# A change to a kernel

A Trainium2 kernel in Tile. Each change is traced through the code before it is run; then its result is given, and at the end why.

## The inputs

From the reference program:

~~~python
D_MODEL = 1024
BATCH = 1
SEQ = 512
DEPTH = 1
GRID_W = 64
CTX_LEN = 256
N_MIX_GROUPS = 4
D_GROUP = D_MODEL // N_MIX_GROUPS
D_MIX = N_MIX_GROUPS * D_GROUP
A_HEADS = 4
A_QK = 32
A_V = D_GROUP // A_HEADS
Q_BLOCK = 128
ROPE_BASE = 10000.0
B_HEADS = 4
B_DIM = D_GROUP // B_HEADS
WIN_R = 8
WIN_C = 16
POOL_SIZES = (2, 4, 8, 16)
POOL_CH = D_GROUP // len(POOL_SIZES)
HY_CH = D_GROUP
HY_ORDER = 2
HY_SHORT = 3
HY_BANDS = 16
HY_EMB = 1 + 2 * HY_BANDS
HY_HIDDEN = 64
HY_SIN_FREQ = 1.0
HY_MIN_DECAY = math.log(1e-2) / 1.5
HY_MAX_DECAY = math.log(1e-2) / 0.3
D_IN = 2 * A_HEADS * 2 * A_QK + A_HEADS * A_V + 3 * B_HEADS * B_DIM + D_GROUP + (HY_ORDER + 1) * HY_CH
N_EXPERTS = 16
N_EXPERT_GROUPS = 4
TOPK_GROUPS = 1
TOP_K = 2
D_EXPERT = 512
EPS = 1e-6
kernel_name = 'hybrid_diffusion_parallel_heads_moe'
F32 = jnp.float32
_drawn_inputs = setup_inputs
def setup_inputs(seed: int = 0) -> dict:
    key = jax.random.key(seed)
    ks = iter(jax.random.split(key, 40))
    def nrm(shape, s):
        return s * jax.random.normal(next(ks), shape, F32)
    return {
        'x': nrm((BATCH, SEQ, D_MODEL), 1.0),
        'c': nrm((BATCH, D_MODEL), 1.0),
        'ctx': nrm((BATCH, CTX_LEN, D_MODEL), 1.0),
        'c_ctx': nrm((D_MODEL,), 1.0),
        'norm1_g': 1.0 + nrm((DEPTH, D_MODEL), 0.1),
        'norm2_g': 1.0 + nrm((DEPTH, D_MODEL), 0.1),
        'ada_w': nrm((DEPTH, D_MODEL, 6 * D_MODEL), 0.5 * D_MODEL ** -0.5),
        'ada_b': nrm((DEPTH, 6 * D_MODEL), 0.02),
        'w_in': nrm((DEPTH, D_MODEL, D_IN), D_MODEL ** -0.5),
        'w_out': nrm((DEPTH, D_MIX, D_MODEL), D_MIX ** -0.5),
        'a_lambda': nrm((DEPTH, 4, A_QK), 0.1),
        'a_subln_g': 1.0 + nrm((DEPTH, A_V), 0.1),
        'b_rpb': nrm((DEPTH, B_HEADS, 2 * WIN_R - 1, 2 * WIN_C - 1), 0.1),
        'pool_w': nrm((DEPTH, len(POOL_SIZES), POOL_CH, POOL_CH), POOL_CH ** -0.5),
        'pool_scale': 1.0 + nrm((DEPTH, D_GROUP), 0.1),
        'hy_short_w': nrm((DEPTH, HY_SHORT, (HY_ORDER + 1) * HY_CH), 0.5),
        'hy_short_b': nrm((DEPTH, (HY_ORDER + 1) * HY_CH), 0.02),
        'hy_f_w1': nrm((DEPTH, HY_EMB, HY_HIDDEN), HY_EMB ** -0.5),
        'hy_f_b1': nrm((DEPTH, HY_HIDDEN), 0.1),
        'hy_f_w2': nrm((DEPTH, HY_HIDDEN, HY_HIDDEN), HY_HIDDEN ** -0.5),
        'hy_f_b2': nrm((DEPTH, HY_HIDDEN), 0.1),
        'hy_f_w3': nrm((DEPTH, HY_HIDDEN, HY_ORDER * 2 * HY_CH), HY_HIDDEN ** -0.5),
        'hy_f_b3': nrm((DEPTH, HY_ORDER * 2 * HY_CH), 0.1),
        'hy_skip': nrm((DEPTH, HY_ORDER, HY_CH), 0.5),
        'router_w': nrm((D_MODEL, N_EXPERTS), D_MODEL ** -0.5),
        'router_b': nrm((N_EXPERTS,), 0.01),
        'moe_w1': nrm((DEPTH, N_EXPERTS, D_MODEL, D_EXPERT), D_MODEL ** -0.5),
        'moe_w3': nrm((DEPTH, N_EXPERTS, D_MODEL, D_EXPERT), D_MODEL ** -0.5),
        'moe_w2': nrm((DEPTH, N_EXPERTS, D_EXPERT, D_MODEL), D_EXPERT ** -0.5),
        'final_g': 1.0 + nrm((D_MODEL,), 0.1),
    }
def setup_inputs(seed=0):
    import zlib
    import numpy as np
    out = dict(_drawn_inputs(seed))
    spreads = {}
    factors = {'a_lambda': 8.0, 'b_rpb': 32.416, 'a_subln_g': 3.203, 'pool_scale': 3.227}
    for name, (base, spread) in spreads.items():
        noise = np.random.default_rng([zlib.crc32(name.encode()), seed]).standard_normal(out[name].shape)
        drawn = base * np.exp(spread * noise) if base else spread * noise
        out[name] = jnp.asarray(drawn.astype(out[name].dtype))
    for name, factor in factors.items():
        out[name] = (out[name] * factor).astype(out[name].dtype)
    return out
~~~

## The kernel

This version passes the check below. Parts that the changes do not touch are left out, as marked.

~~~python
import math
from contextlib import ExitStack
import concourse.bass as bass
import concourse.tile as tile
from concourse import mybir
from concourse._compat import with_exitstack
F32 = mybir.dt.float32
F32R = mybir.dt.float32r
I32 = mybir.dt.int32
AF = mybir.ActivationFunctionType
ALU = mybir.AluOpType
AX = mybir.AxisListType
PSUM = bass.MemoryType.PSUM
DRAM = bass.MemoryType.DRAM
S = 512
# ... lines 16 to 30 left out
C_ID, C_ROT, C_BONE, C_ONES, C_LT = 0, 128, 256, 384, 512
# ... lines 32 to 41 left out
def tile_hybrid_block(ctx, tc, ins, out):
    nc = tc.nc
    V, A, G, T, SY = nc.vector, nc.scalar, nc.gpsimd, nc.tensor, nc.sync
# ... lines 45 to 50 left out
    def classes(pool, *sizes):
        def get(shape, dt, name, bufs=None):
            n = 4 * math.prod(shape[1:])
            for size, cnt in sizes:
                if n <= size:
                    return pool.tile(shape, dt, tag=f"c{size}", name=name, bufs=cnt)
            raise ValueError(name)
        return get
# ... lines 59 to 64 left out
        T.matmul(ps, a[0], b[0], start=start, stop=False)
        T.matmul(ps, a[0], b[1], start=False, stop=False)
        T.matmul(ps, a[1], b[0], start=False, stop=stop)
# ... lines 68 to 73 left out
    dr = ctx.enter_context(tc.tile_pool(name="dr", bufs=1, space=DRAM))
    NRAW, NWH = 2, 2
    class Weights:
        def __init__(self, srcs, ahead=2, tags=("raw",)):
            self.srcs, self.ahead, self.tags = srcs, ahead, tags
            self.raw, self.hi, self.ld, self.n = {}, {}, {}, 0
        def load(self, upto):
            for i in range(len(self.raw), min(upto, len(self.srcs))):
# ... lines 82 to 84 left out
                self.ld[i] = SY.dma_start(t, self.srcs[i][0])
                self.raw[i] = t
        def split(self, upto):
            for i in range(len(self.hi), min(upto, len(self.srcs))):
                self.load(i + 1)
                if not self.srcs[i][1]:
# ... lines 91 to 94 left out
                if len(self.srcs[i]) > 2:
                    self.srcs[i][2](self.raw[i])
                split(hi, lo, self.raw[i], self.srcs[i][1])
                self.hi[i] = [hi, lo]
        def next(self):
            self.n += 1
            return self.get(self.n - 1)
        def get(self, i):
            self.load(i + 1 + self.ahead)
            self.split(i + 1)
            if self.hi[i] is None:
                return self.raw[i]
            return self.hi[i]
    def behind(ins, first, sync=True):
        kind = mybir.DependencyClass.Sync if sync else mybir.DependencyClass.NoSync
        tc.add_manual_dep(ins.ins, first.ins.name, mybir.DependencyInfo(kind, mybir.DependencyReason.DATA),
# ... lines 111 to 127 left out
    SY.dma_start(cvec, ins["cc"])
    ca = cst.tile([128, NC_A], F32, name="ca")
    SY.dma_start(ca, ins["ca"])
    ident = ca[:, C_ID:C_ID + 128]
    rotp = ca[:, C_ROT:C_ROT + 128]
    bone = ca[:, C_BONE:C_BONE + 128]
    ones = ca[:, C_ONES:C_ONES + 128]
# ... lines 135 to 139 left out
    vec = cst.tile([128, ins["vec"].shape[1]], F32, name="vec")
    SY.dma_start(vec, ins["vec"])
# ... lines 142 to 147 left out
    G.dma_start(w1s, ins["hw1"])
    w2s = cst.tile([64, 66], F32, name="w2s")
    G.dma_start(w2s, ins["hw2"])
    epsb = cst.tile([128, 1], F32, name="epsb")
    V.memset(epsb, EPS)
    xd, cd = ins["x"], ins["ctx"]
# ... lines 154 to 161 left out
    rowd = dr.tile([4, 1024], F32, name="rowd")
# ... lines 163 to 166 left out
    def xbank(name, shape=(128, 512)):
        return psx.tile(list(shape), F32, tag="x", name=name, bufs=2)
    def jbank(name, shape=(128, 512)):
        return psx.tile(list(shape), F32, tag="j", name=name, bufs=2)
    def tbank(name, shape=(128, 512)):
        return pst.tile(list(shape), F32, tag="t", name=name, bufs=4)
    W1 = Weights([(ins["ada1"][c], None) for c in range(8)], ahead=5, tags=("raw", "wh", "wl"))
    htp, htp_s = open_pool("htp", "right")
    def hslot(i, shape, name):
        return htp.tile(shape, F32R, tag=f"h{i}", name=name, bufs=1)
# ... lines 177 to 179 left out
        A.activation(dst, ssq, AF.Sqrt, scale=1.0 / n, bias=epsb)
        V.reciprocal(dst, dst)
    def load_x(src, nt, first=None):
        xs = []
        for j in range(nt):
            t = t1.tile([128, 1024], F32, tag="xin", name="xin", bufs=6)
            d = SY.dma_start(t, src[j * 128:(j + 1) * 128, :])
            if first is not None:
                behind(d, first, False)
            xs.append(t)
# ... lines 190 to 203 left out
    SY.dma_start(zt, ins["zt"])
    w3s = fw([65, 1024], F32, "w3s")
    SY.dma_start(w3s, ins["hw3"])
    dec = fw([128, 4, 256], F32, "dec")
    SY.dma_start(dec, ins["dec"])
# ... lines 209 to 212 left out
    SY.dma_start(skp, ins["skip"].partition_broadcast(128))
    dftf = [[dftp.tile([128, 2, 4, 128], F32R, name=f"fwd{ft}{q}") for q in range(2)] for ft in range(2)]
    def sine(dst, p, bias):
        u = fw([64, 512], F32, "su")
        k = fw([64, 512], F32, "sk")
        V.tensor_scalar(u, p, bias, None, op0=ALU.add)
        V.tensor_scalar(k, u, TWO_PI_INV, MAGIC, op0=ALU.mult, op1=ALU.add)
        V.tensor_scalar(k, k, MAGIC, None, op0=ALU.subtract)
        V.scalar_tensor_tensor(u, k, -PI_A, u, op0=ALU.mult, op1=ALU.add)
        V.scalar_tensor_tensor(u, k, -PI_B, u, op0=ALU.mult, op1=ALU.add)
        V.scalar_tensor_tensor(u, k, -PI_C, u, op0=ALU.mult, op1=ALU.add)
        V.tensor_scalar(u, u, PI_MAX, -PI_MAX, op0=ALU.min, op1=ALU.max)
        A.activation(dst, u, AF.Sin)
    def filters():
        p = xbank("f1", (64, 512))
        T.matmul(p, w1s, zt, start=True, stop=True)
# ... lines 229 to 232 left out
        p = xbank("f2", (64, 512))
# ... lines 234 to 238 left out
        for n in range(2):
            hh = fw([128, 4, 2, 256], F32, "hh")
            sqs = fw([128, 2, 256], F32, "sqs")
            for j in range(4):
                p = xbank("f3")
                T.matmul(p, h2[:, j * 128:(j + 1) * 128], w3s[:, n * 512:(n + 1) * 512], start=True, stop=True)
                V.tensor_tensor(hh[:, j], p.rearrange("p (a c) -> p a c", a=2),
                                dec[:, j, None, :].to_broadcast([128, 2, 256]), op=ALU.mult)
# ... lines 247 to 250 left out
                if n == 0 and j in (1, 2):
                    for q in range(2):
                        behind(G.dma_start(dftf[j - 1][q], ins["dftf"][:, j - 1, q]), W1.ld[LD_D])
# ... lines 254 to 261 left out
            ss = xbank("ss", (128, 256))
            for dd in range(2):
                T.matmul(ss, ones, sqs[:, dd, :], start=(dd == 0), stop=(dd == 1))
# ... lines 265 to 268 left out
            for ft in range(2):
                fwd = dftf[ft]
                pk = []
                for m in range(4):
                    p = xbank("fk", (128, 256))
                    for st in range(2):
                        j = (m % 2) * 2 + st
                        mm3(p, [w[:, st, m, :] for w in fwd], [w[:, j] for w in hsp["s" if m < 2 else "d"]],
                            st == 0, st == 1)
                    if m % 2 == 0:
                        t2 = fw([128, 2, 256], F32, "fk")
                        pk.append(t2)
                    V.tensor_tensor(t2[:, m % 2], p, rn, op=ALU.mult)
                    if m == 0:
                        V.scalar_tensor_tensor(t2[:, 0], skp[:, n], 1.0 / 512.0, t2[:, 0], op0=ALU.mult, op1=ALU.add)
                    yield m % 2
                k = fw([128, 4, 256], F32, "kt")
                G.tensor_add(k[:, 0, :], pk[0][:, 0], pk[0][:, 1])
                G.tensor_add(k[:, 1, :], pk[1][:, 0], pk[1][:, 1])
                G.tensor_sub(k[:, 2, :], pk[0][:, 0], pk[0][:, 1])
                G.tensor_sub(k[:, 3, :], pk[1][:, 1], pk[1][:, 0])
# ... lines 290 to 295 stand in the diff
    sel = cst.tile([34, 2], F32, name="sel")
    V.memset(sel, 0.0)
    for q in (0, 32):
        V.tensor_copy(sel[q:q + 2], ident[q:q + 2, q:q + 2])
    adr = [t1.tile([34, 256], F32, name=f"adr{i}") for i in range(2)]
    for t in adr:
        V.memset(t, 0.0)
    def ada1():
        for c in range(8):
            wv = W1.next().rearrange("p (k n) -> p k n", k=8)
            p = jbank("ad", (34, 256))
            for k in range(8):
                q = k % 2 * 32
                T.matmul(p[q:q + 2], sl[:, k, :], wv[:, k, :], start=(k < 2), stop=(k >= 6))
            r = adr[c % 2]
# ... lines 311 to 315 left out
        V.tensor_tensor(md, pm, adab[:, :, None].to_broadcast([128, 16, 2]), op=ALU.add)
        V.tensor_scalar_add(m1, md[:, 8:16, :], 1.0)
        V.tensor_tensor(m1, m1, n1g[:, :, None].to_broadcast([128, 8, 2]), op=ALU.mult)
    def modulate(xs, vi):
        nt = len(xs)
        n = nt * 128
        for k in range(8):
            p = tbank("xt")
            for j in range(nt):
                T.transpose(p[:, j * 128:(j + 1) * 128], xs[j][:, k * 128:(k + 1) * 128], ident)
# ... lines 326 to 331 left out
            V.tensor_scalar(hf[:, :n], p[:, :n], m1[:, k, vi:vi + 1], md[:, k, vi:vi + 1], op0=ALU.mult, op1=ALU.add)
            (G if k % 2 else V).tensor_sub(lo, hf[:, :n], f(hi))
            yield
    flt = filters()
    def some(g, n):
        for _ in range(n):
            next(g, None)
    some(flt, 3)
    norm_x(xs_l)
    ad1 = ada1()
    some(ad1, 4)
    some(flt, 5)
    run(ad1)
    hT = [[hslot(q * 2 + i, [128, 4, 512], f"ht{q}{i}") for i in range(2)] for q in range(2)]
    hC = [hslot(4 + q, [128, 8, 256], f"hc{q}") for q in range(2)]
    xs_c = load_x(cd, 2, W1.ld[7])
    run(modulate(xs_l, 0))
    norm_x(xs_c)
# ... lines 350 to 378 stand in the diff
    for g, nx in zip(GS, GS[1:] + (None,)):
        if nx is not None:
            at[nx] = len(srcs)
            srcs.append((ins["w_in"][nx], G))
        ada_at[g] = [ada_seq.pop(0) for _ in range(ADA_N.get(g, 0))]
# ... lines 384 to 393 stand in the diff
            t = t.rearrange("p (k n) -> p k n", k=4)
            g = gb["g1"][:, None, half * 512:(half + 1) * 512].to_broadcast([128, 4, 512])
            V.tensor_tensor(t, t, g, op=ALU.mult)
        return go
    gb = {}
    srcs += [(ins["w_out"][half * 2 + kh], G, gate_w(half)) for kh in (1, 0) for half in range(2)]
    W2 = Weights(srcs)
    acc_of = {}
    fins = []
    def flush():
        while fins:
            ada_fin(*fins.pop())
    def mid(g, get):
        k = GS.index(g) + 1
# ... lines 408 to 419 stand in the diff
        return [t.rearrange("p (k n) -> p k n", k=8) for t in w]
    def proj_T(g, with_ctx, use, get=None):
        w = proj_w(g)
        for m in range(2):
            pl = jbank("pl")
            for k in range(8):
                mm3(pl, [t[:, k, m * 128:(m + 1) * 128] for t in w], [hT[q][k // 4][:, k % 4, :] for q in range(2)],
                    k == 0, k == 7)
                if k % 2 == 1:
                    yield
            pc = None
            if with_ctx:
                pc = jbank("pc", (128, 256))
                for k in range(8):
# ... lines 434 to 437 left out
            if m == 0:
                mid(g, get)
            use(m, pl, pc)
    def proj_N(g, use, get):
        w = proj_w(g)
        for j in range(6):
            p = jbank("pn", (128, 256))
# ... lines 445 to 450 left out
            if j == 2:
                mid(g, get)
            use(j, p)
    mixt, put = {}, []
    def put_mix(get, kt_, src):
# ... lines 456 to 459 left out
        put.append(kt_)
        t = get([128, 2, 512], F32R, "mx")
        split(t[:, 0], t[:, 1], src)
        SY.dma_start(mixd[kt_ // 2, :, :, kt_ % 2, :], f(t[:]))
# ... lines 464 to 474 left out
    def use_aqk(dst, rope, scale=1.0):
        def use(m, pl, pc):
# ... lines 477 to 480 left out
            t = pw([128, 512], F32, "at")
# ... lines 482 to 490 left out
            for i in range(2):
                SY.dma_start(dst[i, m * 128:(m + 1) * 128, :], f(qs[:, i, :n]))
        return use
    def put_v(dst, get):
        def use(j, p):
            t = get([128, 256], F32, "bvs")
            (A.copy if j % 2 else V.tensor_copy)(t, p)
            SY.dma_start(dst[j * 128:(j + 1) * 128, :], t)
        return use
    def projA():
        rope = pw([128, 2, 512], F32, "rope")
        G.dma_start(rope, ins["rope"])
# ... lines 503 to 515 left out
    def short_conv(u, g, m, pl):
# ... lines 517 to 519 left out
        A.activation(u, hb, AF.Identity, scale=shw[:, 6 + ct:7 + ct], bias=shb[:, ct:ct + 1])
        V.scalar_tensor_tensor(u[:, 1:512], hb[:, 0:511], shw[:, ct:ct + 1], u[:, 1:512], op0=ALU.mult, op1=ALU.add)
        V.scalar_tensor_tensor(u[:, 0:511], hb[:, 1:512], shw[:, 12 + ct:13 + ct], u[:, 0:511], op0=ALU.mult,
                               op1=ALU.add)
    def tr_time(u):
        p = sbank("ut")
        uu = u.rearrange("p (s q) -> p s q", q=2)
        for j in range(4):
            T.transpose(p[:, j * 128:(j + 1) * 128], uu[:, (j % 2) * 128:(j % 2) * 128 + 128, j // 2], ident)
# ... lines 529 to 542 left out
    for par in range(2):
        for q in range(2):
            G.dma_start(dfti[par][q], ins["dfti"][:, par, q])
    def spectra(n, src, ys, n0, n1):
        for ft in range(2):
            fwd = dftf[ft]
            K = hw([128, 4, 256], F32, "kt")
            SY.dma_start(K, kspec[n, ft])
            bank = xbank if ft == 0 else sbank
            pe, po = bank("pe"), bank("po")
            for par, pp in ((0, pe), (1, po)):
                for cs in range(2):
                    for st in range(2):
                        mm3(pp[:, cs * 256:(cs + 1) * 256],
                            [w[:, st, cs * 2 + par, :] for w in fwd],
# ... lines 558 to 585 left out
            ys.append(y)
            if ft == 1:
                yield n1 - n1 // 2
    def hyconv():
# ... lines 590 to 592 left out
        for par in range(2):
            p = xbank("pz")
            gi = dfti[par]
            for st in range(2):
                for ft in range(2):
                    for cs in range(2):
                        mm3(p[:, st * 256:(st + 1) * 256],
                            [gi[q][:, ft, cs, st * 128:(st + 1) * 128] for q in range(2)],
                            [ys[ft][:, q, par * 2 + cs, :] for q in range(2)],
                            ft == 0 and cs == 0, ft == 1 and cs == 1)
# ... lines 603 to 608 left out
        for m in range(2):
            p = xbank("py")
            for par in range(2):
                for ft in range(2):
                    for cs in range(2):
                        mm3(p[:, par * 256:(par + 1) * 256],
                            [ys[ft][:, q, par * 2 + cs, m * 128:(m + 1) * 128] for q in range(2)],
                            [dfti[par][q][:, ft, cs, :] for q in range(2)],
                            ft == 0 and cs == 0, ft == 1 and cs == 1)
            o = hw([128, 512], F32, "mo")
            for par in range(2):
                V.tensor_tensor(o.rearrange("p (c q r) -> p q r c", q=2, r=8)[:, par],
                                p[:, par * 256:(par + 1) * 256].rearrange("p (r c) -> p r c", r=8),
                                x2c[:, m, :].rearrange("p (r c q) -> p q r c", r=8, q=2)[:, par], op=ALU.mult)
# ... lines 623 to 637 left out
    SY.dma_start(gb["g1"], rowd[0].partition_broadcast(128))
# ... lines 639 to 643 left out
    def attnA():
        avs = aw([128, 6, 256], F32, "av")
        SY.dma_start(avs, avd.rearrange("(j p) c -> p j c", p=128))
        tiles = [(h, qt) for h in range(4) for qt in range(4)]
        qk, ss, st = {}, {}, {}
        def load(h):
            qs = aw([96, 2, 512], F32R, "qst")
            ks = aw([96, 2, 768], F32R, "kst")
            for cmp in range(2):
                r0 = h * 64 + cmp * 32
                for i, (qi, ki) in enumerate(((0, 0), (1, 0), (0, 1))):
                    SY.dma_start(f(qs[i * 32:(i + 1) * 32, cmp, :]), qd[qi, r0:r0 + 32, :])
                    SY.dma_start(f(ks[i * 32:(i + 1) * 32, cmp, :]), kd[ki, r0:r0 + 32, :])
# ... lines 657 to 664 left out
        def av(h, qp, aT):
            po = xbank("poA", (128, 256))
# ... lines 667 to 670 left out
        def soft(ti, h, qt):
# ... lines 672 to 675 left out
            for cmp in range(2):
                s = ss.pop((h, qt, cmp))
# ... lines 678 to 680 left out
                if ti + 1 < 16:
                    scores(*tiles[ti + 1], cmp)
# ... lines 683 to 688 left out
            V.scalar_tensor_tensor(a, e[:, 1, :], l[:, 1:2], a, op0=ALU.mult, op1=ALU.add)
            prob[h, qt] = a
            yield 1
        def outp(h, qt):
            a = prob.pop((h, qt))
# ... lines 694 to 699 left out
            for g in range(2):
                n = 4 if g == 0 else 2
                p = xbank("tA", (128, n * 128))
                for i in range(n):
                    c = g * 4 + i
                    T.transpose(p[:, i * 128:(i + 1) * 128], a[:, c * 128:(c + 1) * 128], ident)
# ... lines 706 to 712 left out
            if qt == 3 and h % 2 == 1:
# ... lines 714 to 717 left out
                p = xbank("msA")
# ... lines 719 to 722 left out
                V.tensor_scalar(o2, o2, sub_g, 0.8, op0=ALU.mult, op1=ALU.mult)
# ... lines 724 to 729 left out
        for ti, (h, qt) in enumerate(tiles):
            yield from soft(ti, h, qt)
            if ti >= LAG:
                yield from outp(*tiles[ti - LAG])
        for ti in range(16 - LAG, 16):
            yield from outp(*tiles[ti])
# ... lines 736 to 749 left out
        A.activation(q, pl, AF.Copy, scale=-0.125)
# ... lines 751 to 754 left out
    G.dma_start(icn, ins["icnt"])
    pwt = cst.tile([128, 2, 128], F32, name="pwt")
    G.dma_start(pwt, ins["poolw"])
    late = []
    def use_pool(m, pl, pc):
# ... lines 760 to 769 left out
            G.tensor_mul(sm[0:64], s2[0:64, PAD:PAD + 512], icn[0:64, 0, :])
            G.tensor_add(s4[64:128, 2:527], s2[64:128, 1:526], s2[64:128, 3:528])
            G.tensor_mul(sm[64:128], s4[64:128, PAD:PAD + 512], icn[64:128, 0, :])
        else:
            G.tensor_add(s4[:, 2:527], s2[:, 1:526], s2[:, 3:528])
            G.tensor_add(s2[:, 4:525], s4[:, 2:523], s4[:, 6:527])
            G.tensor_mul(sm[0:64], s2[0:64, PAD:PAD + 512], icn[0:64, 1, :])
            G.tensor_add(s4[64:128, 8:520], s2[64:128, 4:516], s2[64:128, 12:524])
            G.tensor_mul(sm[64:128], s4[64:128, PAD:PAD + 512], icn[64:128, 1, :])
        G.tensor_sub(sm, sm, ub[:, PAD:PAD + 512])
        def fin():
            p = jbank("pp")
            T.matmul(p, pwt[:, m, :], sm, start=True, stop=True)
            o = pw([128, 512], F32, "po")
            A.activation(o.rearrange("p (c r) -> p r c", r=8), p.rearrange("p (r c) -> p r c", r=8), AF.Copy,
# ... lines 785 to 794 stand in the diff
        for i, _ in enumerate(proj_N(5, put_v(bvd, pw), pw)):
            if i in (2, 3):
                late.pop(0)()
            yield
# ... lines 799 to 805 stand in the diff
        pw_s.close()
        htp_s.close()
        rel["rt"], _s = open_pool("rt", "right")
        ctx.enter_context(_s)
        rel["r2"], rel["r2_s"] = open_pool("r2", "right")
        for g in range(2):
            mixt[g] = rel["r2"].tile([128, 2, 2, 512], F32R, tag="r2", name=f"mix{g}", bufs=2)
        for kt_ in put:
            if kt_ < 4:
                G.dma_start(f(mixt[kt_ // 2][:, :, kt_ % 2]), mixd[kt_ // 2, :, :, kt_ % 2])
        bp_, rel["bp"] = open_pool("bp", "right")
        def bw(shape, dt, name, n):
            return bp_.tile(shape, dt, tag=name, name=name, bufs=n)
        far = [bw([128, 2, 512], F32R, "bq", 1), bw([128, 2, 768], F32R, "bk", 1)]
        bvs = [(bw([128, 6, 128], F32, "bv", 2), bw([128, 3, 128], F32, "bvx", 2)) for _ in range(2)]
        b1 = [bw([128, 4, 256], F32, "bias", 2) for _ in range(2)]
        e1 = bw([128, 4, 256], F32, "eT", NET)
        o1 = bw([128, 512], F32, "oB", 2)
        tiles = [(h, qt) for h in range(4) for qt in range(4)]
        ld, sB, st = {}, {}, {}
        def load(hp):
            if hp == 0:
                bk, bq = near["bk"], near["bq"]
            else:
                bq, bk = far
                SY.dma_start(f(bk[:]), bkd)
                SY.dma_start(f(bq[:]), bqd)
            bv, bvx = bvs[hp]
            cs_ = slice(hp * 128, hp * 128 + 128)
            SY.dma_start(bv, bvd[:, cs_].rearrange("(j p) c -> p j c", p=128))
            SY.dma_start(bvx, bvd[64:448, cs_].rearrange("(j p) c -> p j c", p=128))
            ld[hp] = (bq, bk, bv, bvx)
        def load_bias(h):
            bias = b1[h] if h < 2 else bw([128, 4, 256], F32, "bias", 2)
            SY.dma_start(bias, ins["bias"][h])
            ld["b", h] = bias
        def scores(h, qt):
            bq, bk, _, _ = ld[h // 2]
            rr = slice((h % 2) * 64, (h % 2) * 64 + 64)
            p = jbank("sB")
# ... lines 846 to 854 left out
        for ti, (h, qt) in enumerate(tiles):
            if qt == LQ and h + 1 < 4:
                load_bias(h + 1)
            if ti == LT:
                load(1)
            if qt == 0 and h % 2 == 0:
                st["os"] = o1 if h == 0 else bw([128, 512], F32, "oB", 2)
            _, _, bv, bvx = ld[h // 2]
            bias = ld["b", h]
            p = sB.pop((h, qt))
            e = bw([128, 512], F32, "eB", NEB)
            ml = cst.tile([128, 4], F32, tag="ml", name="ml", bufs=6)
            V.tensor_sub(e[:, :256], p[:, :256], bias[:, qt, :])
            A.copy(e[:, 256:], p[:, 256:])
            V.tensor_reduce(ml[:, 0:1], e, axis=AX.X, op=ALU.min)
            A.activation(e, e, AF.Exp, scale=-1.0, bias=ml[:, 0:1], accum_out=ml[:, 1:2])
            V.reciprocal(ml[:, 1:2], ml[:, 1:2])
            A.activation(e, e, AF.Copy, scale=ml[:, 1:2])
            yield 1
# ... lines 874 to 886 stand in the diff
            eT = st["eT"]
            p = xbank("tB")
            for i in range(4):
                T.transpose(p[:, i * 128:(i + 1) * 128], e[:, i * 128:(i + 1) * 128], ident)
            (A.copy if ti % 2 else V.tensor_copy)(eT[:, :, qq * 128:qq * 128 + 128],
                                                  p.rearrange("p (c q) -> p c q", q=128))
            if qq == 1:
                yield 1
                qp = qt // 2
                po = xbank("poB", (128, 256))
                for i in range(2):
                    T.matmul(po, bv[:, 4 + i, :], eT[:, 2 + i, :], start=(i == 0), stop=False)
                for q2 in range(2):
                    qt_ = qp * 2 + q2
                    for i in range(2):
# ... lines 902 to 909 left out
    def load_mix(pool, g):
        mixt[g] = pool.tile([128, 2, 2, 512], F32R, name=f"mix{g}")
        SY.dma_start(f(mixt[g][:]), mixd[g])
# ... lines 913 to 917 left out
    for n in attnA():
        acc_ += n * RATE
        while acc_ >= 1:
# ... lines 921 to 931 left out
    def wo_unit(w, half, j, kh, ks):
        p = psb.tile([128, 512], F32, tag="w", name="pw", bufs=4)
        for k in ks:
            mt = mixt[kh * 2 + k // 2]
            mm3(p, [mt[:, q, k % 2, j * 128:(j + 1) * 128] for q in range(2)],
                [w[q].rearrange("p (k n) -> p k n", k=4)[:, k, :] for q in range(2)], k == ks[0], k == ks[-1])
        xv = xl[j][:, half * 512:(half + 1) * 512]
        V.tensor_add(xv, p, xv)
    w2 = []
    def wout1():
        for g in (3, 2):
            load_mix(wd_, g)
        for j in range(4):
            SY.dma_start(xl[j], xd[j * 128:(j + 1) * 128, :])
        SY.dma_start(rw, ins["rw"])
        SY.dma_start(n2b, ins["n2g"].partition_broadcast(128))
# ... lines 948 to 950 left out
        for half in range(2):
            w = W2.next()
            for j in range(4):
                wo_unit(w, half, j, 1, (2, 3, 0, 1))
                yield
        for half in range(2):
            w2.append(W2.next())
            for j in range(4):
                wo_unit(w2[half], half, j, 0, (0, 1, 2))
# ... lines 960 to 973 left out
    def brow(i, name):
        t = we([128, 1024], F32, name)
        SY.dma_start(t, rowd[i].partition_broadcast(128))
# ... lines 977 to 979 left out
    V.scalar_tensor_tensor(mcol[:, 1], mcol[:, 1], 1.0, n2c, op0=ALU.add, op1=ALU.mult)
    rwb = we([128, 8, 16], F32, "rwb")
    V.tensor_tensor(rwb, rw, mcol[:, 0, :, None].to_broadcast([128, 8, 16]), op=ALU.mult)
# ... lines 983 to 985 left out
    p = jbank("b16", (128, 16))
    T.matmul(p, ones, rsum, start=True, stop=True)
    A.copy(b16, p)
    rw2 = rt_.tile([128, 8, 16], F32, name="rw2")
    V.tensor_tensor(rw2, rw, mcol[:, 1, :, None].to_broadcast([128, 8, 16]), op=ALU.mult)
    sh2b, sc2b = brow(1, "sh2b"), brow(2, "sc2b")
    V.scalar_tensor_tensor(sc2b, sc2b, 1.0, n2b, op0=ALU.add, op1=ALU.mult)
    plT = {}
    def rlogit(j, half):
        p = psb.tile([128, 512], F32, tag="w", name="tH", bufs=4)
        for i in range(4):
            k = half * 4 + i
            T.transpose(p[:, i * 128:(i + 1) * 128], xl[j][:, k * 128:(k + 1) * 128], ident)
        ht = we([128, 4, 128], F32, "htr")
        A.copy(ht, p.rearrange("p (c q) -> p c q", q=128))
        if half == 0:
            plT[j] = jbank("plT", (16, 128))
        for i in range(4):
            k = half * 4 + i
            T.matmul(plT[j], rw2[:, k, :], ht[:, i, :], start=(k == 0), stop=(k == 7))
    put_h = {}
    def rnorm(j):
# ... lines 1008 to 1010 left out
        A.activation(s1, xv, AF.Square, accum_out=r)
# ... lines 1012 to 1014 left out
        p = xbank("pl2", (128, 16))
        T.transpose(p, lt, ident[0:16, 0:16])
        V.scalar_tensor_tensor(lg[:, j, :], p, r, b16, op0=ALU.mult, op1=ALU.add)
        G.dma_start(xld[j * 128:(j + 1) * 128, :], xv)
        hl = we([128, 1024], F32, "hl")
        for n in range(2):
            cs_ = slice(n * 512, n * 512 + 512)
            V.scalar_tensor_tensor(hl[:, cs_], xv[:, cs_], r, sc2b[:, cs_], op0=ALU.mult, op1=ALU.mult)
# ... lines 1023 to 1026 left out
    units = [(j, half) for j in range(4) for half in range(2)]
    for n, (j, half) in enumerate(units):
        wo_unit(w2[half], half, j, 0, (3,))
        if n > 0:
            rlogit(*units[n - 1])
            if half == 0:
# ... lines 1033 to 1049 left out
    b4 = lambda t: t[:, None, :].to_broadcast([128, 4, 16])
    mx = small([128, 4, 1], "r_mx")
    V.tensor_reduce(mx, lg, axis=AX.X, op=ALU.max)
    sco = small([128, 4, 16], "r_sc")
    V.tensor_tensor(sco, lg, mx.to_broadcast([128, 4, 16]), op=ALU.subtract)
# ... lines 1055 to 1058 left out
    V.tensor_reduce(mx, sco, axis=AX.X, op=ALU.add)
    V.reciprocal(mx, mx)
    V.tensor_tensor(sco, sco, mx.to_broadcast([128, 4, 16]), op=ALU.mult)
    sel = small([128, 4, 16], "r_sel")
    V.tensor_tensor(sel, sco, b4(rbias), op=ALU.add)
# ... lines 1064 to 1069 left out
    V.tensor_reduce(fl(gs), pr, axis=AX.X, op=ALU.max)
    def ranks(dst, src, n, nm):
        t = small([128, n, 4, 2, 4], "rk" + nm)
        o = src[:, :, None, :].to_broadcast([128, n, 4, 4])
        m = src[:, :, :, None].to_broadcast([128, n, 4, 4])
        V.tensor_tensor(t[:, :, :, 0, :], o, m, op=ALU.is_equal)
        V.tensor_tensor(t[:, :, :, 1, :], o, m, op=ALU.is_gt)
        V.tensor_tensor(t[:, :, :, 0, :], t[:, :, :, 0, :], bef[:, None].to_broadcast([128, n, 4, 4]), op=ALU.mult)
# ... lines 1078 to 1085 left out
    for k in range(2):
        V.scalar_tensor_tensor(jg(oh[:, k]), jg(erk), float(k), gm.to_broadcast([128, 16, 4]), op0=ALU.is_equal,
                               op1=ALU.mult)
    M = small([128, 4, 16], "r_M")
    V.tensor_add(M, oh[:, 0], oh[:, 1])
    pc_ = xbank("pcnt", (128, 64))
    T.matmul(pc_, ones, fl(M), start=True, stop=True)
    pp_ = xbank("ppos", (128, 64))
    T.matmul(pp_, ltri, fl(M), start=True, stop=True)
# ... lines 1095 to 1098 left out
    V.scalar_tensor_tensor(key, cnt, 16.0, ekey, op0=ALU.mult, op1=ALU.add)
    cmp_ = small([128, 16, 16], "r_cmp")
    V.tensor_tensor(cmp_, key[:, None, :].to_broadcast([128, 16, 16]),
                    key[:, :, None].to_broadcast([128, 16, 16]), op=ALU.is_gt)
    rk = small([128, 16], "r_rk")
    V.tensor_reduce(rk, cmp_, axis=AX.X, op=ALU.add)
# ... lines 1105 to 1108 left out
    V.tensor_scalar(un, rk, ND_LO - 0.5, -3.0, op0=ALU.is_gt, op1=ALU.mult)
# ... lines 1110 to 1121 left out
    def place(get, base, op):
        s_ = get([128, 4, 16], F32, "p_s")
        v_ = get([128, 4, 16], F32, "p_v")
        V.scalar_tensor_tensor(s_, pos, 1.0 / 128.0, b4(base), op0=ALU.mult, op1=ALU.add)
        V.scalar_tensor_tensor(v_, pos, -1.0 / 64.0, b4(un), op0=ALU.mult, op1=op)
        V.tensor_mul(s_, s_, v_)
        t_ = get([128, 2, 4, 16], F32, "p_t")
        V.tensor_tensor(t_, oh, s_[:, None].to_broadcast([128, 2, 4, 16]), op=ALU.mult)
        sk = get([128, 8], F32, "p_sk")
        V.tensor_reduce(sk.rearrange("p (k j) -> p k j", k=2), t_, axis=AX.X, op=ALU.add)
        q_ = get([128, 8], F32, "p_q")
        V.tensor_scalar(q_, sk, MAGIC, None, op0=ALU.add)
        V.tensor_scalar(q_, q_, MAGIC, None, op0=ALU.subtract)
        r_ = get([128, 8], F32, "p_r")
        V.tensor_sub(r_, sk, q_)
        V.tensor_scalar(r_, r_, 128.0, 128.0 * HALF, op0=ALU.mult, op1=ALU.add)
        return q_, r_
    def spread(ohp, q_, r_, msk, k4, nt):
        o = V.tensor_tensor(ohp[:, k4], iota[:, None, :].to_broadcast([128, 4, 128]),
                        r_[:, k4, None].to_broadcast([128, 4, 128]), op=ALU.is_equal)
        V.tensor_tensor(msk[:, k4], iota[:, None, 0:nt].to_broadcast([128, 4, nt]),
                        q_[:, k4, None].to_broadcast([128, 4, nt]), op=ALU.is_equal)
        return o
    def lookup(p, ohp, oht, msk, val, k4, after=None, vafter=None):
        nt, nv = msk.shape[2], val.shape[2]
        o = V.tensor_tensor(oht[:, k4], msk[:, k4, None, :].to_broadcast([128, 4, nv, nt]),
                        val[:, k4, :, None].to_broadcast([128, 4, nv, nt]), op=ALU.mult)
# ... lines 1149 to 1161 left out
    pid = xbank("pid", (128, 1, NS))
# ... lines 1163 to 1167 left out
    V.tensor_scalar(ids, pid, OOB, None, op0=ALU.add)
    NXG = 2
    order = [0, 1, 2, 8, 3, 9, 10, 4, 11, 5, 12, 6, 13, 7, 14, 15]
    tiles = []
    for s in order:
        for q in range(2 if ND_LO <= s < ND_LO + ND else 1):
            col = s + q + (s > ND_LO) + (s > ND_LO + 1)
            tiles.append((s, q, s < ND_LO or s >= NE - NSM or (s == ND_LO + 1 and q == 1), col))
# ... lines 1176 to 1181 left out
        return G.indirect_dma_start(out=xg[0:rows], out_offset=None, in_=hld[:, :],
                                    in_offset=bass.IndirectOffsetOnAxis(ap=tab["ids"][0:rows, 0, tix:tix + 1], axis=0),
                                    bounds_check=511, oob_is_err=False)
# ... lines 1185 to 1188 left out
    behind(V.tensor_tensor(tt, oh, sco[:, None].to_broadcast([128, 2, 4, 16]), op=ALU.mult), crit, False)
    V.tensor_reduce(gate, tt, axis=AX.X, op=ALU.add)
# ... lines 1191 to 1193 left out
    V.tensor_tensor(gate, gate, gsum[:, None, :].to_broadcast([128, 2, 4]), op=ALU.mult)
# ... lines 1195 to 1200 left out
    pgt = jbank("pgt", (128, 2, NS))
# ... lines 1202 to 1207 left out
    behind(V.tensor_tensor(cmp_, rk[:, None, :].to_broadcast([128, 16, 16]),
                           iota[:, 0:16, None].to_broadcast([128, 16, 16]), op=ALU.is_equal), crit, False)
    V.tensor_tensor(cmp_, cmp_, iota[:, None, 0:16].to_broadcast([128, 16, 16]), op=ALU.mult)
    eos = small([128, 16], "r_eos")
    V.tensor_reduce(eos, cmp_, axis=AX.X, op=ALU.add)
# ... lines 1213 to 1215 left out
    behind(V.tensor_scalar(cap, un, -64.0, None, op0=ALU.mult), crit, False)
# ... lines 1217 to 1219 left out
    V.tensor_scalar(nx, cd, 0.5, None, op0=ALU.is_gt)
    for th in (128.5, 256.5, 384.5):
        V.scalar_tensor_tensor(nx, cd, th, nx, op0=ALU.is_gt, op1=ALU.add)
# ... lines 1223 to 1225 left out
    V.tensor_tensor_scan(xi, nx, zz, 0.0, op0=ALU.add, op1=ALU.add)
# ... lines 1227 to 1240 left out
    mw = ins["moe_w"]
    mwr = mw.rearrange("e c p n -> (e c p) n")
    g2b = rb_.tile([128, 1024], F32, tag="gb", name="g2b", bufs=1)
    SY.dma_start(g2b, rowd[3].partition_broadcast(128))
    def x_prep(xg, get, small=False):
        r = 64 if small else 128
        xT = get([128, 8, r], F32, "xT")
        for g in range(2):
            p = psm.tile([128, 4, r], F32, tag="tp", name="tpx", bufs=2)
            for i in range(4):
                k = g * 4 + i
                T.transpose(p[:, i, :], xg[0:r, k * 128:(k + 1) * 128], ident[0:r, 0:r])
# ... lines 1253 to 1257 left out
    def R(key, ins):
        rec.setdefault(key, ins)
        return ins
# ... lines 1261 to 1270 left out
    def up(st, c, w):
        if c == 0:
            tag, n = st.get("pt", ("h", 2))
# ... lines 1274 to 1278 left out
    def act(st, tix, get):
        ph = st["ph"]
        r = 128
        if st["small"]:
            r = 64
            sb = get([64, 2, 512], F32, "hsum")
# ... lines 1285 to 1288 left out
        hs = get([r, 512], F32, "hs")
        z = "z" if st is sts[-1] else "-"
        R("si" + z, A.activation(hs, ph[:, 0], AF.Silu))
        R("st" + z, V.scalar_tensor_tensor(hs, hs, tab["gsl"][0:r, tix:tix + 1], ph[:, 1], op0=ALU.mult, op1=ALU.mult))
        st["hs"] = hs
    def act_t(st, get):
        r = 64 if st["small"] else 128
        p = psm.tile([128, 4, r], F32, tag="tp", name="tph", bufs=2)
        for i in range(4):
            R("xt%d" % i + ("z" if st is sts[-1] else "-"),
              T.transpose(p[:, i, :], st["hs"][:, i * 128:(i + 1) * 128], ident[0:r, 0:r]))
        z = "z" if st is sts[-1] else "-"
        st["hx"] = get([128, 4, r], F32, "hx")
# ... lines 1302 to 1313 left out
                st["py"] = [p[:, 0], psm.tile([128, 512], F32, tag="tp", name="y1", bufs=2)]
# ... lines 1315 to 1330 left out
    def finish(st, tix, get, parts=1):
        r = 64 if st["small"] else 128
        ysb = get([r, 1024], F32, "ysb")
# ... lines 1334 to 1343 left out
        G.indirect_dma_start(out=xld[:, :],
                             out_offset=bass.IndirectOffsetOnAxis(ap=tab["ids"][0:r, 0, tix:tix + 1], axis=0),
                             in_=ysb, in_offset=None, bounds_check=511, oob_is_err=False, compute_op=ALU.add)
    AHEAD = 3
    LAST = 2
    of = lambda s: [t for t, x in enumerate(tiles) if x[0] == s]
# ... lines 1350 to 1361 left out
    for i, (t, c) in enumerate(steps):
        k = (tiles[t][0], c)
        if k not in chunks:
            chunks.append(k)
# ... lines 1366 to 1368 left out
    def paced(ins):
        if len(flight) >= 3:
            tc.add_manual_dep(ins.ins, flight[-3].ins.name,
                              mybir.DependencyInfo(mybir.DependencyClass.Sync, mybir.DependencyReason.DATA),
                              reason="loads in flight")
        flight.append(ins)
# ... lines 1375 to 1386 left out
    def load_w(t, s, c):
        if s < 2:
            src = mw[s, c]
        else:
            if s not in eids:
                eids[s] = SY.value_load(eosi[0:1, s:s + 1], min_val=0, max_val=NE - 1)
            src = mw[bass.ds(eids[s], 1), c].rearrange("e p n -> p (e n)")
        if (s, c) not in byc:
            paced(SY.dma_start(t, src))
            return
        src = mw[bass.ds(eids[s], 1), 4:6].rearrange("e c p (k n) -> p (e c) k n", k=2)
        for cs_ in cuts((s, c)):
            o = (c - 4) * 512
            for i in range(2):
                ld = SY.dma_start(k4v(t)[:, 2 * i:2 * i + 2, cs_], src[:, i, :, o + cs_.start:o + cs_.stop])
            flight.append(ld)
# ... lines 1403 to 1412 left out
    def ensure(k, i):
        while k not in raws or (len(raws) < len(chunks) and
# ... lines 1415 to 1429 left out
    V.tensor_copy(dup, ident[:, None, 0:64].to_broadcast([128, 2, 64]))
# ... lines 1431 to 1443 left out
    def dense_oh():
        t = mo_.tile([128, NDN, 512], F32R, tag="xg", name="ohd", bufs=NXG)
        for i in range(NDN):
            ohd.append(t[:, i])
# ... lines 1448 to 1450 left out
    def dense_y(st, get, n, cs):
        if n == 0:
            st["yd"] = [get([64, 1024], F32, "ysb"), get([128, 1024], F32R, "yhi")]
        for c in cs:
# ... lines 1455 to 1476 left out
    for i, (t, c) in enumerate(steps):
# ... lines 1478 to 1480 left out
        while prepped[0] < len(tiles) and first[prepped[0]] <= i + AHEAD:
# ... lines 1482 to 1503 left out
    half = lambda t, i: t[:, (i % 2) * 1024:(i % 2) * 1024 + 1024]
    big, n = [], len(chunks)
    while len(big) < 5:
        if ring[n % NS_][0] not in (rc_, wsp):
            big.append(ring_tile(n, "fin"))
        n += 1
    xvs = [half(big[j // 2], j) for j in range(4)]
    os_ = [half(big[2 + j // 2], j) for j in range(4)]
    fg = half(big[4], 0)
    r0 = [cst.tile([128, 2], F32, name=f"xr{j}") for j in range(4)]
    SY.dma_start(fg, ins["fg"].partition_broadcast(128))
    def last(skip=0):
        for j in range(4):
            o = SY.dma_start(xvs[j], xld[j * 128:(j + 1) * 128, :])
            if j == 0:
                behind(o, flight[-1], False)
        for n in range(2):
# ... lines 1521 to 1523 left out
            for j in range(4):
# ... lines 1525 to 1534 left out
                R(f"t{j}", V.scalar_tensor_tensor(o[:, H[1]], xv[:, H[1]], r, fg[:, H[1]], op0=ALU.mult, op1=ALU.mult))
                for h in H:
                    SY.dma_start(out[j * 128:(j + 1) * 128, h], o[:, h])
# ... lines 1538 to 1548 left out
    with tc.If(nxv > 0):
# ... lines 1550 to 1559 left out
        for i in range(6):
            V.tensor_scalar(wi[:, :, i], xe, 768.0, 128.0 * i, op0=ALU.mult, op1=ALU.add)
        V.tensor_tensor(wi, wi, tokid[:, 0:1, None].to_broadcast([128, NX, 6]), op=ALU.add)
# ... lines 1563 to 1566 left out
        V.scalar_tensor_tensor(xb, cap, -1.0 / 128.0, xb, op0=ALU.mult, op1=ALU.add)
# ... lines 1568 to 1572 left out
        for nm, val in (("i", vid), ("g", vg)):
# ... lines 1574 to 1579 left out
            px.append(p)
# ... lines 1581 to 1609 left out
def _consts():
# ... lines 1611 to 1637 left out
    row = (t_of // 64).astype(f32)
    col = (t_of % 64).astype(f32)
    ang = np.concatenate([row[:, None] * inv, col[:, None] * inv], axis=-1).astype(f32)
    cs = np.stack([np.cos(ang), np.sin(ang)], 0).astype(f32)
    c["rope"] = np.ascontiguousarray(cs[:, :, i % 16].transpose(2, 0, 1))
# ... lines 1643 to 1656 left out
    wo = 2 * np.pi * (2 * s + 1)[:, None] * fr[None, :] / 1024
    mats = [np.cos(we), np.cos(wo), np.sin(we), np.sin(wo), np.cos(we).T, np.sin(we).T]
# ... lines 1659 to 1667 left out
    ti = np.arange(S)
    for w in (2, 4, 8, 16):
        cnt.append(np.clip(ti + w // 2, 0, S) - np.clip(ti - w // 2, 0, S))
# ... lines 1671 to 1673 left out
def _layout(inp):
# ... lines 1675 to 1702 left out
    d["ada2"] = ada[:, 2048:].reshape(4, 2, 128, 4, 1024).transpose(3, 0, 2, 1, 4).reshape(4, 4, 128, 2048)
    d["adab2"] = g["ada_b"][0, 2048:].reshape(4, 1024)
    d["w_in"] = g["w_in"][0].reshape(8, 128, 10, 256).transpose(2, 1, 0, 3).reshape(10, 128, 2048)
    d["w_out"] = g["w_out"][0].reshape(2, 4, 128, 2, 512).transpose(3, 0, 2, 1, 4).reshape(4, 128, 2048)
# ... lines 1707 to 1752 left out
~~~

## The check

Each version is built for the chip and then run in the instruction-level simulator with its race detector on. The run must end, and the outputs must be finite and agree with the reference within bounds. A version can fail by a data race, a semaphore race, a deadlock, NaN or inf, wrong values, a read of memory that it has not written, or a refusal by the build. The simulator fills memory that was never written with NaN and refuses most reads of bytes that still belong to an earlier tile. Tile gives a tile its slot at its first write; tiles of one tag take their slots in the order in which the code first writes them, while other ready work may be reordered; a deadlock over slots is found when the kernel is built.

## Change 1, to the kernel above

~~~diff
--- before.py
+++ after.py
@@ -290,6 +290,8 @@
                 G.dma_start(kspec[n, ft], k)
     sl = cst.tile([128, 8, 2], F32, name="sl")
     A.activation(sl, cvec, AF.Silu)
+    sl32 = htp.tile([128, 8, 32], F32, name="sl32")
+    V.tensor_copy(sl32, sl[:, :, 0:1].to_broadcast([128, 8, 32]))
     pm = pst.tile([128, 16, 2], F32, tag="t", name="pm", bufs=4)
     md = cst.tile([128, 16, 2], F32, name="md")
     m1 = cst.tile([128, 8, 2], F32, name="m1")
@@ -350,29 +352,33 @@
     run(modulate(xs_c, 1))
     t1_s.close()
     sbank = tbank
-    def ada_acc(get, i):
-        acc = get([128, 1024], F32, "acc") if get else htp.tile([128, 1024], F32, tag="acc", name="acc", bufs=1)
-        G.memset(acc, 0.0)
-        SY.dma_start(acc[0:1, :], ins["adab2"][i:i + 1, :])
+    def ada_acc(i):
+        acc = htp.tile([64, 512], F32, tag="acc", name="acc", bufs=1)
+        V.memset(acc, 0.0)
+        for q in range(2):
+            SY.dma_start(acc[q * 32:q * 32 + 1, :], ins["adab2"][i:i + 1, q * 512:(q + 1) * 512])
         return acc
-    def ada_step(t, acc, c):
-        for k in range(2):
-            V.scalar_tensor_tensor(acc, t[:, k * 1024:(k + 1) * 1024], sl[:, c * 2 + k, 0:1], acc, op0=ALU.mult,
-                                   op1=ALU.add)
+    def ada_steps(cs, ts, acc):
+        p = xbank("ad2", (64, 512))
+        n = len(cs) * 2
+        for e in range(n):
+            t = ts[e // 2][:, (e % 2) * 1024:(e % 2) * 1024 + 1024]
+            w = sl32[:, cs[e // 2] * 2 + e % 2, :]
+            for q in range(2):
+                T.matmul(p[q * 32:q * 32 + 32], w, t[:, q * 512:(q + 1) * 512], start=(e == 0), stop=(e == n - 1))
+        V.tensor_add(acc, p, acc)
     mcol = cst.tile([128, 2, 8], F32, name="mcol")
     def ada_fin(i, acc):
         for q in range(2):
-            p = jbank("mr", (1, 512))
-            T.matmul(p, ones[:, 0:1], acc[:, q * 512:(q + 1) * 512], start=True, stop=True)
-            V.tensor_copy(acc[0:1, q * 512:(q + 1) * 512], p)
-        A.dma_start(rowd[i:i + 1, :], acc[0:1, :])
+            A.dma_start(rowd[i:i + 1, q * 512:(q + 1) * 512], acc[q * 32:q * 32 + 1, :])
         if i in (1, 2):
-            p = jbank("rcol", (128, 8))
+            p = xbank("rcol", (128, 8))
             for k in range(8):
-                T.transpose(p[:, k:k + 1], acc[0:1, k * 128:(k + 1) * 128], ident[0:1, 0:1])
+                q = k // 4 * 32
+                T.transpose(p[:, k:k + 1], acc[q:q + 1, k % 4 * 128:k % 4 * 128 + 128], ident[q:q + 1, q:q + 1])
             V.tensor_copy(mcol[:, i - 1], p)
     GS = (1, 0, 9, 7, 8, 2, 4, 6, 5, 3)
-    ADA_N = {1: 1, 0: 1, 9: 1, 7: 2, 8: 2, 2: 2, 4: 2, 6: 2, 5: 2, 3: 1}
+    ADA_N = {0: 2, 9: 2, 7: 2, 8: 2, 2: 2, 4: 2, 6: 2, 5: 2}
     ada_seq = [(i, c) for i in range(4) for c in range(4)]
     ada_at = {}
     srcs, at = [(ins["w_in"][GS[0]], G)], {GS[0]: 0}
@@ -384,10 +390,6 @@
         for i, c in ada_at[g]:
             at[i, c] = len(srcs)
             srcs.append((ins["ada2"][i, c], None))
-    rest = [(i, c) for i, c in ada_seq]
-    for i, c in rest:
-        at[i, c] = len(srcs)
-        srcs.append((ins["ada2"][i, c], None))
     at["wo"] = len(srcs)
     def gate_w(half):
         def go(t):
@@ -408,12 +410,16 @@
         flush()
         if k < len(GS):
             W2.split(at[GS[k]] + 1)
-        for i, c in ada_at[g]:
-            if c == 0:
+        seq = list(ada_at[g])
+        while seq:
+            i = seq[0][0]
+            cs = [c for i_, c in seq if i_ == i]
+            seq = seq[len(cs):]
+            if cs[0] == 0:
                 flush()
-                acc_of[i] = ada_acc(None, i)
-            ada_step(W2.get(at[i, c]), acc_of[i], c)
-            if c == 3:
+                acc_of[i] = ada_acc(i)
+            ada_steps(cs, [W2.get(at[i, c]) for c in cs], acc_of[i])
+            if cs[-1] == 3:
                 fins.append((i, acc_of[i]))
     def proj_w(g):
         w = W2.get(at[g])
@@ -785,10 +791,6 @@
                          scale=psc[:, m:m + 1])
             put_mix(pw, 4 + m, o)
         late.append(fin)
-    a2 = lambda i: [(ins["ada2"][i, c], None) for c in range(4)]
-    ad = a2(0) + a2(1) + a2(2) + a2(3)
-    wo = [(ins["w_out"][half * 2 + kh], G) for kh in (1, 0) for half in range(2)]
-    pin = lambda g: [(ins["w_in"][g], G)]
     def projB():
         yield from proj_T(4, True, use_bk, pw)
         yield from proj_T(6, False, use_pool, pw)
@@ -799,7 +801,6 @@
         yield from proj_T(3, False, use_bq, pw)
         flush()
         W2.n = at["wo"]
-    R0, RK = 0, 1
     LQ, LT = 2, 5
     NET, NEB = 2, 5
     def attnB():
@@ -874,13 +875,6 @@
             if ti + 2 < 16:
                 scores(*tiles[ti + 2])
             yield 1
-            if rest and ti >= R0 and ti % RK == 0:
-                i, c = rest.pop(0)
-                if c == 0:
-                    acc_of[i] = ada_acc(lambda s, d, n: bw(s, d, n, 1), i)
-                ada_step(W2.get(at[i, c]), acc_of[i], c)
-                if not rest:
-                    fins.append((i, acc_of[i]))
             qq = qt % 2
             if qq == 0:
                 st["eT"] = e1 if ti == 0 else bw([128, 4, 256], F32, "eT", NET)
~~~

### Trace

1. The hunks, in order.
- Hunk 1: adds `sl32` [128, 8, 32] fp32 in `htp`, written by a VectorE broadcast copy of `sl[:, :, 0:1]`.
- Hunk 2: `acc` becomes [64, 512], tag "acc", one buffer. `ada_steps` replaces `ada_step` with matmuls into `xbank("ad2", (64, 512))`, tag "x". `ada_fin` loses the "mr" matmuls, stores two half rows, and moves "rcol" from tag "j" to tag "x". `ADA_N` changes.
- Hunk 3: removes `rest`.
- Hunk 4: `mid` groups the chunks of one `i` and fetches them with `[W2.get(at[i, c]) for c in cs]` (tag "raw").
- Hunks 5 and 6: remove `a2`, `ad`, `wo`, `pin`, `R0`, `RK`.
- Hunk 7: removes the `rest` block from `attnB`.

2. Layout. `ada2[i, c]` is `reshape(4, 2, 128, 4, 1024).transpose(3, 0, 2, 1, 4)`: partition p, columns k·1024 + n hold contraction row (2c + k)·128 + p. In `ada_steps`, e = 0 takes chunk `cs[0]`, k = 0, and `sl32[:, cs[0]*2, :]`. e = 3 takes `cs[1]`, k = 1, index `cs[1]*2 + 1`, at most 7. The pairing equals the old `sl[:, c * 2 + k, 0:1]`. `w` is [128, 32] with 32 equal columns, so all 32 partitions of `p[q*32:q*32+32]` receive the same sum for columns q·512 to q·512 + 511. The output is 512 fp32, one bank.

3. Can two open groups in one bank clear each other? The issue order is (e0,q0,start), (e0,q1,start), (e1,q0), and so on. The Trainium skill, page "PSUM — Partial Sum Buffer", states that a first matmul clears the written-bits over the bank only on the 32-partition quadrants it writes, and that groups in different quadrants are independent. q = 0 writes partitions 0 to 31, and q = 1 writes 32 to 63. Both have all 128 contraction rows, so they are column tiles of one row tile. The slices `p[q * 32:q * 32 + 32]` close the suspicion. All 64 × 512 elements are written before `V.tensor_add(acc, p, acc)`, which has one PSUM input and one SBUF input.

4. `acc`. `V.memset(acc, 0.0)` writes all 64 partitions. Two DMAs put bias columns 0 to 511 on partition 0 and 512 to 1023 on partition 32. Each `i` gets two `ada_steps` calls, so partition 0 ends as bias + chunks 0 to 3. `ada_fin` reads only partitions 0 and 32, and stores each to its half of `rowd[i]`. The old sum over partitions by `ones[:, 0:1]` is now the matmul contraction.

5. The "rcol" transposes. k = 0: q = 0, `acc[0:1, 0:128]`, `ident[0:1, 0:1]`. k = 3: `acc[0:1, 384:512]`. k = 4: q = 32, `acc[32:33, 0:128]`, which is row column 512, with `ident[32:33, 32:33]` = 1. k = 7: `acc[32:33, 384:512]`. Indices and start partitions agree between the two operands.

6. Do these eight writes conflict in one bank? All land in the single tile `p`, shape (128, 8), on partitions 0 to 127, so on all four quadrants of one bank. Transposes k = 0 to 3 read from SBUF partition 0, and k = 4 to 7 read from partition 32. The Trainium skill, page "TensorE: Matmul & The Clock Gate", states that the row tile position follows the operands' start partition, and that matmuls in different row groups run concurrently, starting a few nanoseconds apart. Before the change all eight used `acc[0:1, ...]`, one row tile. Now k = 3 (row tile 0) and k = 4 (row tile 32) are adjacent on TensorE with nothing between them. They write different columns, so no data dependency joins them, and Tile gives two TensorE instructions on one bank queue order only. The PSUM page states that two TensorE writes from different row tiles of one tiling mode into one bank × quadrant collide, and that software must synchronize them. No semaphore, `behind` or separate tile appears in the loop. This is a PSUM bank conflict, first issued in `ada_fin(1, ...)`.

7. When that is reached. `ADA_N` sums to 8 × 2 = 16, so `ada_seq` empties and the removed `rest` would have been empty; the old total was also 16, so the `attnB` block never issued anything and no wait goes with it. Assignment: g = 0 gets (0,0),(0,1); 9 gets (0,2),(0,3); 7 and 8 get i = 1; 2 and 4 get i = 2; 6 and 5 get i = 3; 1 and 3 get none. `fins` receives i = 1 in `mid(8)`, and the `flush()` at the top of `mid(2)` runs `ada_fin(1)`. i = 2 repeats the pattern in `mid(6)`. i = 3 is flushed in `mid(3)`, before `htp_s.close()`.

8. Does the two-chunk fetch deadlock on "raw"? `NRAW, NWH = 2, 2`. `srcs` runs 0: w1, 1: w0, 2: w9, 3: (0,0), 4: (0,1), 5: w7, 6: (0,2). In `mid(0)`, `W2.split(3)` has traced the split that frees raw 2. `get(3)` traces loads up to 5, and `get(4)` up to 6. With two slots, 3 follows 1, 4 follows 2, 5 follows 3 and 6 follows 4. The matmuls need 3 and 4 together, which fit. Load 5 waits for its slot until the matmuls reading 3 finish, so those must need nothing that waits for load 5. The bias DMAs in `ada_acc` are traced before both gets, and only `V.tensor_add` needs them. In `mid(9)`, sources 6 and 7 are the pair, with 5 split just before. The printed lines show no cycle. The tag and buffer count in lines 82 to 84 are left out.

9. Tag "x" has two buffers and is shared with `filters`, `hyconv` and `attnA`. "ad2" is written and read inside one `ada_steps` call with no `yield`, and so is "rcol" inside `ada_fin`. In `spectra`, `pe` and `po` take both slots for ft = 0. If a projection's `mid` were traced while both had unread results traced later, "ad2" would wait only until VectorE reads them, unless those reads depend on "ad2" or on work that waits for it. The interleaving lines and lines 558 to 585 are left out, so this is undecided. Moving "rcol" off "j" lowers pressure on `pl` and `pc`.

10. Remaining places. `sl32` is written right after `A.activation(sl, cvec, AF.Silu)`, its only source, and first read in `mid(0)`. It costs 1 KiB per partition while "acc" shrinks from 4 KiB to 2 KiB. With `bufs=1`, the next `ada_acc` follows `flush()`, so the earlier `acc` has all readers traced. Uses of the removed names appear in no printed line.

11. Weighing. Values, indices and initialization check out. The slot questions of steps 8 and 9 would show at build time but are only possible, resting on omitted lines. The conflict of step 6 follows from printed lines: row tiles 0 and 32 write one bank back to back, for i = 1 and i = 2, with no ordering beyond the queue. It ranks first. The forecast is a PSUM bank conflict, with a pass as the main alternative should the run not flag single-column writes.

Verdict before the run: it fails with a data race (chance of passing: 30 in 100).

### Result

The version failed with a data race.

~~~text
PsumBankConflict: PSUM bank conflict (core 0): PE WRITE(rcol_1599) and the earlier PE WRITE(rcol_1599) both use PSUM bank 0, partitions 0-31, and nothing orders them: the earlier instruction is PE instruction #798 and engine PE is only synchronized with PE instructions through #722. PSUM collision: two Tensor Engine matmuls from different row tiles (stationary operands at SBUF partitions 0 and 32, tiling mode 32x128) write the same PSUM bank quadrant (partitions 0-127 and 0-127) without ordering. The PE array runs different row tiles of one tiling mode concurrently; on trn2 this is NRT error 1004 (PSUM_COLLISION) at 4 or more fp32 columns per matmul and silently wrong sums at 1-2 columns.
Prior Instruction I-1603 :  PE Matmult out=[dt.float32@rcol_1599_set+3:[[8, 128], [1, 1]]] in=[dt.float32@ca_68_set:[[812, 1], [1, 1]], dt.float32@acc_1200_set+384:[[512, 1], [1, 128]]] start_tensor_calc=True stop_tensor_calc=True is_transpose=True tile_size=(32, 128) tile_position=(0, 0) 
Current Instruction I-1604 :  PE Matmult wait:S[DMAHW1_49]>=112 out=[dt.float32@rcol_1599_set+4:[[8, 128], [1, 1]]] in=[dt.float32@ca_68_set+26016:[[812, 1], [1, 1]], dt.float32@acc_1200_set+16384:[[512, 1], [1, 128]]] start_tensor_calc=True stop_tensor_calc=True is_transpose=True tile_size=(32, 128) tile_position=(32, 0) 
~~~

## Trying a fix

Step 6 found this fault. The message's writes at `rcol` columns 3 and 4 are its k = 3 and k = 4, with row tiles 0 and 32 in bank 0. Each row tile needs its own PSUM tile; half-row stores and column-tiled sums can stay.

~~~diff
--- before.py
+++ after.py
@@ -373,9 +373,10 @@
             A.dma_start(rowd[i:i + 1, q * 512:(q + 1) * 512], acc[q * 32:q * 32 + 1, :])
         if i in (1, 2):
-            p = xbank("rcol", (128, 8))
-            for k in range(8):
-                q = k // 4 * 32
-                T.transpose(p[:, k:k + 1], acc[q:q + 1, k % 4 * 128:k % 4 * 128 + 128], ident[q:q + 1, q:q + 1])
-            V.tensor_copy(mcol[:, i - 1], p)
+            for h in range(2):
+                p = xbank("rcol", (128, 4))
+                q = h * 32
+                for k in range(4):
+                    T.transpose(p[:, k:k + 1], acc[q:q + 1, k * 128:(k + 1) * 128], ident[q:q + 1, q:q + 1])
+                V.tensor_copy(mcol[:, i - 1, h * 4:(h + 1) * 4], p)
     GS = (1, 0, 9, 7, 8, 2, 4, 6, 5, 3)
     ADA_N = {0: 2, 9: 2, 7: 2, 8: 2, 2: 2, 4: 2, 6: 2, 5: 2}
~~~

The halves now write separate tiles: while both live they have different banks, and reuse of one slot waits for the VectorE copy that follows the first four transposes. Columns 0 to 3 and 4 to 7 of `mcol` are still all written. Each `ada_fin` for i = 1 or 2 takes one more "x" tile, no more space. The risk is a slot cycle through left-out interleaving, or a later fault that this early stop hid; a pass is more likely. Chance of passing: 84 in 100.

The patched version passed the check.

The run confirms that separate tiles per row tile end the conflict and that the values agree; the patched version was not run on a chip. The patch cures the fault: the second four transposes no longer share a live bank with the first four. It gives up no part of the change, only one more "x" tile and one more VectorE copy per `ada_fin` with transposes. The printed lines show no other place to mend.

## Why change 1 failed

The deciding rule stands in the Trainium skill, page "PSUM — Partial Sum Buffer": TensorE writes from different row tiles of one tiling mode into one bank × quadrant need synchronization, which queue order does not give. Before the change every "rcol" transpose read `acc[0:1, ...]`, one row tile, so queue order sufficed. The chip is exposed too: the page reports silently wrong sums at 1 to 2 columns, and these writes have one (not run).

The trace in hindsight. The forecast was right, and step 6 decided it. Step 8 rested on the left-out tag and buffer count of the weight loads, and step 9 on the left-out interleaving. Both doubts are settled: the failing version was built and reached the simulator, so no deadlock over slots existed, and the patched version passed with the two-chunk fetch, "ad2" and "rcol" on tag "x". The doubt in step 11 is settled as well: single-column writes are flagged. The message does not name `i`; the first call with transposes, `ada_fin(1, ...)` of step 7, is likely.

To carry over. When a change gives matmuls or transposes operands at different SBUF start partitions, as 0 and 32 here, check whether writes from the different row tiles land in the same PSUM bank and quadrant with no synchronization between them. Disjoint columns and TensorE queue order do not keep them apart.
